# A change to a kernel

A Trainium2 kernel in raw Bass. Each change is traced through the code before it is run; then its result is given, and at the end why.

## The inputs

From the reference program:

~~~python
D_MODEL = 1024
BATCH = 1
SEQ = 256
DEPTH = 2
HEAD_DIM = 64
MIX_WIDTH = D_MODEL
N_HEADS_A = (MIX_WIDTH // 2) // (2 * HEAD_DIM)
DV_A = 2 * HEAD_DIM
N_HEADS_B = (MIX_WIDTH // 2) // HEAD_DIM
DILATED_PATTERNS = ((128, 1), (512, 4), (2048, 16))
N_HEADS_C = (MIX_WIDTH // 2) // HEAD_DIM
MOBA_BLOCK = 256
MOBA_TOPK = 3
MOBA_Q_CHUNK = 16
N_HEADS_D = (MIX_WIDTH // 2) // HEAD_DIM
FORGET_BIAS_INIT = 4.0
Q_BLOCK = 128
NUM_BUCKETS = 32
MAX_DISTANCE = 128
N_BIAS_HEADS = max(N_HEADS_A + N_HEADS_B, N_HEADS_C)
D_FF = -(-8 * D_MODEL // (3 * 256)) * 256
LN_EPS = 1e-5
DEEPNORM_ALPHA = (2 * DEPTH) ** 0.25
DEEPNORM_BETA = (8 * DEPTH) ** -0.25
ATTN_SCALE = HEAD_DIM ** -0.5
AB_SIZES = [N_HEADS_A * 2 * HEAD_DIM, N_HEADS_A * 2 * HEAD_DIM, N_HEADS_A * DV_A,
            N_HEADS_B * HEAD_DIM, N_HEADS_B * HEAD_DIM, N_HEADS_B * HEAD_DIM]
CD_SIZES = [N_HEADS_C * HEAD_DIM] * 3 + [N_HEADS_D * HEAD_DIM] * 3 + [N_HEADS_D]
IN_AB = sum(AB_SIZES)
NA_KH = 8
def setup_inputs(seed=0):
    out = dict(first_inputs(seed))
    for name, value in second_inputs(seed + 1).items():
        if name != "x":
            out[name + "_2"] = value
    return out
def setup_inputs(seed=0):
    import zlib
    import numpy as np
    out = dict(_drawn_inputs(seed))
    spreads = {}
    factors = {'b_ada': 3.955,
     'diff_subln_g': 8.0,
     'forget_b': 32.056,
     'b_ada_2': 2.797,
     'norm_g_2': 8.0,
     'qk_norm_g_2': 8.0,
     'na_rpb_2': 8.0,
     'wa_sink_2': 8.0}
    for name, (base, spread) in spreads.items():
        noise = np.random.default_rng([zlib.crc32(name.encode()), seed]).standard_normal(out[name].shape)
        drawn = base * np.exp(spread * noise) if base else spread * noise
        out[name] = jnp.asarray(drawn.astype(out[name].dtype))
    for name, factor in factors.items():
        out[name] = (out[name] * factor).astype(out[name].dtype)
    return out
~~~

## The kernel

This version passes the check below. Parts that the changes do not touch are left out, as marked.

~~~python
from contextlib import ExitStack
import numpy as np
import concourse.bass as bass
from concourse import mybir
F32 = mybir.dt.float32
F32R = mybir.dt.float32r
ALU = mybir.AluOpType
ACT = mybir.ActivationFunctionType
AX = mybir.AxisListType
P = 128
D = 1024
NT = D // P
T = 256
# ... lines 14 to 17 left out
CW = 256
KC = 8
PIECE = 2
SPLIT = 4
RAW = 4
# ... lines 23 to 32 left out
def shape_constants():
# ... lines 34 to 40 left out
    for kv in range(2):
        m = np.zeros((P, P), f)
        m[kv * HD + np.arange(P) % HD, np.arange(P)] = 1
        c[f"dup{kv}"] = m
# ... lines 45 to 77 left out
class Tally:
    def __init__(self, sem, credit=0):
        self.sem, self.total, self.credit = sem, credit, credit
    def take(self, n):
        at = self.total
        self.total += n
        return at
class At:
    def __init__(self, reg, u, unroll, n):
        self.reg, self.u, self.unroll, self.n = reg, u, unroll, n
    def __call__(self, f):
        first = f(self.u)
        if self.reg is None:
            return first
        steps = [f(self.u + self.unroll * k) for k in range(self.n)]
        by = steps[1] - steps[0]
        assert all(b - a == by for a, b in zip(steps, steps[1:])), steps
        return self.reg * by + first if by else first
def each(eng, lo, hi, unroll, body, chain=None, links=0):
    n = (hi - lo) // unroll
    if n < 2:
        for s in range(lo, hi):
            body(At(None, s, 1, 1))
        return
    with eng.Fori(0, n) as reg:
        if chain:
            chain.enter(reg, links)
        for u in range(unroll):
            body(At(reg, lo + u, unroll, n))
        if chain:
            chain.leave(n)
    for s in range(lo + n * unroll, hi):
        body(At(None, s, 1, 1))
class Chain:
    def __init__(self, eng, sem):
        self.eng, self.sem, self.k, self.reg, self.per = eng, sem, 0, None, 0
    def enter(self, reg, per):
        self.reg, self.per, self.start = reg, per, self.k
    def leave(self, n):
        assert self.k - self.start == self.per, (self.k - self.start, self.per)
        self.k, self.reg = self.start + n * self.per, None
    def link(self, ins):
        self.k += 1
        ins.then_inc(self.sem, 1)
        self.eng.wait_ge(self.sem, self.reg * self.per + self.k if self.reg is not None else self.k)
class Chunk:
    def __init__(self, n, kind, weight, k0, kt, c0, cw, order):
        self.n, self.kind, self.weight = n, kind, weight
        self.k0, self.kt, self.c0, self.cw, self.order = k0, kt, c0, cw, order
        self.pieces = []
class Piece:
    def __init__(self, g, chunk, k0, kt):
        self.g, self.chunk, self.k0, self.kt = g, chunk, k0, kt
class Stage:
    def __init__(self, kind, *, a_out=None, ada=None, bias=None, bias_in=None, chunks=None, diff=None,
                 first=None, gain=None, gain_b=None, gate=None, groups=None, h_wait=None, half=None, hidden=None,
                 hi=None, host=None, items=None, koff=None, ktile=None, last_ln=None, layer=None, hosted=None,
                 mm=None, n=None, name=None, nblk=None, normed=None, o_wait=None, out=None, pairs=None,
                 q_in=None, qoff=None, qtile=None, ready=None, rmm=None, ro=None, root=None, rows=None, sums=None, scale=None,
                 shift=None, silu=None, sink=None, sq=None, steps=None, take=None, unroll=None, vblk=None,
                 vcol=None, vrow=None, vw=None, what=None, x=None, x_out=None, a32=None):
        self.kind, self.a_out, self.ada, self.bias, self.bias_in = kind, a_out, ada, bias, bias_in
        self.chunks, self.diff, self.first, self.gain, self.gain_b = chunks, diff, first, gain, gain_b
        self.gate, self.groups, self.h_wait, self.half, self.hidden = gate, groups, h_wait, half, hidden
        self.hi, self.host, self.items, self.koff, self.ktile = hi, host, items, koff, ktile
        self.last_ln, self.layer, self.hosted, self.mm, self.n = last_ln, layer, hosted, mm, n
        self.name, self.nblk, self.normed, self.o_wait, self.out = name, nblk, normed, o_wait, out
        self.pairs, self.q_in, self.qoff, self.qtile, self.ready = pairs, q_in, qoff, qtile, ready
        self.rmm, self.ro, self.root, self.rows, self.sums, self.scale = rmm, ro, root, rows, sums, scale
        self.shift, self.silu, self.sink, self.sq, self.steps = shift, silu, sink, sq, steps
        self.take, self.unroll, self.vblk, self.vcol, self.vrow = take, unroll, vblk, vcol, vrow
        self.vw, self.what, self.x, self.x_out, self.a32 = vw, what, x, x_out, a32
class Group:
    def __init__(self, n, tally, done):
        self.n, self.tally, self.done = n, tally, done
class Item:
    def __init__(self, what, chunk, grp, host, n):
        self.what, self.chunk, self.grp, self.host, self.n = what, chunk, grp, host, n
class Rows:
# ... lines 157 to 164 stand in the diff
        _build(nc, ctx, a, c, out)
def _build(nc, ctx, a, c, out):
    def sem(name):
        return ctx.enter_context(nc.semaphore(name))
    def sb(name, shape, dt=F32):
        return ctx.enter_context(nc.sbuf_tensor(name, shape, dt))
    X = sb("X", [P, NT, 2 * T])
    HH = sb("H_hi", [P, NT, 2 * T], F32R)
    HL = sb("H_lo", [P, NT, 2 * T], F32R)
    RAWS = sb("raw_weights", [P, RAW, KC * CW])
    WH = sb("weight_hi", [P, SPLIT, PIECE * CW], F32R)
    WL = sb("weight_lo", [P, SPLIT, PIECE * CW], F32R)
# ... lines 177 to 192 left out
    ACC = sb("ada_partial", [P, 2, 2, CW])
# ... lines 194 to 204 left out
    def region(name, shape, dt=F32, at=None):
        size = 4 * int(np.prod(shape[1:]))
        if at is None:
# ... lines 208 to 254 left out
    landed = [sem(f"chunk_landed{i}") for i in range(RAW)]
# ... lines 256 to 290 left out
    W = {"ada": [a["w_ada"][0], a["w_ada"][1], a["w_ada_2"][0], a["w_ada_2"][1]]}
    counts = {"a": 0, "f": 0}
    def view(w):
        return w.rearrange("(t p) n -> p t n", p=P)
    def chunk(kind, w, k0, kt, c0, cw=CW, order=None):
        ch = Chunk(len(CHUNKS), kind, w, k0, kt, c0, cw, order)
        CHUNKS.append(ch)
        if kind == "g":
            for k in range(0, kt, PIECE):
                pc = Piece(len(PIECES), ch, k, min(PIECE, kt - k))
                PIECES.append(pc)
                ch.pieces.append(pc)
        else:
            ch.raw_order = counts[kind]
            counts[kind] += 1
        return ch
    def group(engine):
        tally = ev_act if engine == "act" else ev_dve
        g = Group(n=len(GROUPS), tally=tally, done=tally.take(1) + 1)
        GROUPS.append(g)
        return g
    ada_at = {"m": 0, "c": 0}
    ADA_CHUNKS = [24, 24, 36, 36]
    def ada_chunk():
        m, k = ada_at["m"], ada_at["c"]
        ch = chunk("a", view(W["ada"][m]), 0, KC, CW * k, order=(m, k))
        ADA.append(ch)
        ada_at["c"] += 1
        if ada_at["c"] == ADA_CHUNKS[m]:
            ada_at.update(m=m + 1, c=0)
        return ch
    PLAN = []
    state = {"q_in": 0, "normed": None}
    def add(kind, **k):
        now = dict(h_wait=h_ready.total, o_wait=o_done.total, a_out=len(ADA), x=x_ready.total,
                   bias_in=bias_in.total, last_ln=False)
        PLAN.append(Stage(kind, **{**now, **k}))
        return PLAN[-1]
    def ada_run(n):
        add("ada", chunks=[ada_chunk() for _ in range(n)])
    def mod(kind, ada, shift, scale, n, gain=None, gain_b=None, last_ln=False):
        s = add(kind, ada=ada, shift=shift, scale=scale, n=n, gain=gain, gain_b=gain_b, last_ln=last_ln)
# ... lines 333 to 336 left out
            if kind == "ln":
                s.mean, s.cen = mean_mm.take(1), centred.take(8)
        if kind == "ln":
            s.x_out = x_ready.take(1)
        if not last_ln:
            s.src = mod_src.take(8) if kind != "mod" else None
            s.hi, s.t2, s.h = (t.take(8) for t in (mod_hi, mod_t2, h_ready))
    def ffn(w_in, w_out, n, ada, gate, half, hosted, first):
# ... lines 345 to 378 stand in the diff
        state.update(q_in=st.done, normed=None)
    def attention(name, pairs, unroll, **k):
        s = add("attn", name=name, pairs=pairs, unroll=unroll, **state, **k)
        s.tper = 2 if s.diff else 4
        s.units, s.bias_in = 4 * pairs, bias_in.total
        s.q, s.v = q_staged.take(pairs), v_staged.take(pairs)
        s.sc, s.mx, s.ex = scores.take(s.units), nmax.take(s.units), exp_done.take(s.units)
        s.sk = sink_done.take(s.units) if s.sink else None
# ... lines 387 to 391 left out
                  bias=bias, out=lambda p: out_tile + p)
    def t5(h0):
        def bias(p, hh, qt):
            return "bias", T * (h0(p, hh)) + (P if qt == 0 else 0), P * (qt + 1)
        return bias
    add("setup")
    ada_run(8)
    mod("mod", 0, 0, 1, T)
# ... lines 400 to 436 stand in the diff
            root=qn_root.take(1), out=qn_out.take(13), rmm=rope_mm.take(7), ro=rope_out.take(7),
            q_in=state["q_in"], bias_in=bias_in.total)
        state["normed"] = (qn_out.total, rope_out.total)
        two = dict(diff=False, nblk=lambda qt: 4, qoff=0, koff=0, vblk=0, vrow=640)
        attention("neighbourhood", 4, 1, sink=None, qtile=lambda p: p, ktile=lambda p: p,
                  vcol=lambda p: P * p, vw=P,
                  bias=lambda p, hh, qt: ("bias", 512 * (2 * p + hh) + T * qt, T), out=lambda p: p, **two)
        attention("window", 4, 2, sink=(lambda p, hh: 8 * l + 2 * p + hh) if l == 0 else
                  (lambda p, hh: 8 + 2 * p + hh), qtile=lambda p: 4 + p, ktile=lambda p: 5 + p // 2,
                  vcol=lambda p: 512 + HD * (p // 2), vw=HD,
                  bias=lambda p, hh, qt: ("window", qt, T), out=lambda p: 4 + p, **two)
        if not last:
            one = dict(diff=False, nblk=lambda qt: 2, qoff=T, koff=T, vblk=2, vrow=640, bias=None)
            attention("context_a", 4, 1, sink=None, qtile=lambda p: p, ktile=lambda p: p,
                      vcol=lambda p: P * p, vw=P, out=lambda p: p, **one)
            attention("context_b", 4, 2, sink=lambda p, hh: 2 * p + hh, qtile=lambda p: 4 + p,
# ... lines 453 to 459 stand in the diff
    assert len(ADA) == sum(ADA_CHUNKS), len(ADA)
    for s, after in zip(PLAN, PLAN[1:] + [None]):
        s.hosted = after.a_out if after else len(ADA)
    def raw_ap(n, kt, cw):
        return RAWS[:, n % RAW, 0:kt * cw].rearrange("p (t n) -> p t n", t=kt)
    def wait_landed(eng, at, f):
        eng.wait_ge(landed[f(at.u).n % RAW], at(lambda s: 16 * (f(s).n // RAW + 1)))
    def wait_slot(eng, at, f):
        if f(at.u).n < RAW:
            return
        before = lambda s: CHUNKS[f(s).n - RAW]
        if before(at.u).kind == "g":
            eng.wait_ge(lo_done, at(lambda s: before(s).pieces[-1].g + 1))
# ... lines 473 to 479 stand in the diff
    block = ctx.enter_context(nc.Block())
    @block.sync
    def _(sp):
        def load(at, f):
            ch = f(at.u)
            wait_slot(sp, at, f)
            src = ch.weight[:, ch.k0:ch.k0 + ch.kt, bass.ds(at(lambda s: f(s).c0), ch.cw)]
            sp.dma_start(raw_ap(ch.n, ch.kt, ch.cw), src).then_inc(landed[ch.n % RAW], 16)
# ... lines 488 to 508 stand in the diff
                    load_one(ch)
            elif s.kind == "qkv":
                for it in s.items:
                    load_one(it.chunk)
                    if it.host:
                        load_one(it.host)
            elif s.kind == "ffn_in":
                ffn_in(s)
            elif s.kind == "proj":
                for g in s.groups:
                    for ch in g.chunks:
                        load_one(ch)
                    if g.host:
                        load_one(g.host)
        sp.wait_ge(out_cp, 4)
        sp.dma_start(out.rearrange("a (q p) d -> p (a q) d", p=P), OUTR[:, :, :]).then_inc(out_dma, 16)
        sp.wait_ge(out_dma, 16)
    @block.gpsimd
    def _(pool):
        chain = Chain(pool, pool_chain)
        def const(dst, src):
            pool.dma_start(dst, src).then_inc(const_in, 16)
        def setup():
            for t in credited:
                pool.sem_inc(t.sem, t.credit)
# ... lines 534 to 545 left out
            chain.link(pool.memset(RPB[:, :, :, :], 0.0))
# ... lines 547 to 580 left out
        def low(s):
# ... lines 582 to 589 left out
            each(pool, 0, 8, 2, tile)
        def ffn_in(s):
            def step(at):
                t = at(lambda k: 2 * k)
                pool.wait_ge(act_hi.sem, at(lambda k: s.hi + k + 1))
                pool.tensor_tensor(AL[:, bass.ds(t, 2), 0:s.n], T2[:, :, 0:s.n],
                                   AH[:, bass.ds(t, 2), 0:s.n].bitcast(F32), ALU.subtract
                                   ).then_inc(act_ready.sem, 1)
            each(pool, 0, 11, 1, step)
        def attn(s):
            vb = VB[:, 0:4 * s.vrow if s.vrow == 640 else 2 * s.vrow].rearrange("p (b n) -> p b n", n=s.vrow)
            nb = s.nblk(1)
            def pair(at):
                wait_apart(pool, scores.sem, at(lambda p: s.sc + 4 * p), pool_waited)
# ... lines 604 to 608 left out
                wait_apart(pool, pv_done.sem, at(lambda p: s.pv + p), pool_waited)
# ... lines 610 to 615 left out
            each(pool, 0, s.pairs, s.unroll, pair)
# ... lines 617 to 632 left out
    def _(pe):
        closed, one = {"at": 0}, At(None, 0, 1, 1)
# ... lines 635 to 640 left out
        def ada(at, f):
            if f(at.u).raw_order > closed["at"]:
                sum_rows(at, lambda s: ADA[f(s).raw_order - 1])
# ... lines 644 to 663 left out
        def features(at, f, grp, kt_all, k_base, xh, xl, n, width=2, left=None, ready=None):
            ch = f(at.u)
            for i, pc in enumerate(ch.pieces):
                pe.wait_ge(lo_done, at(lambda s: f(s).pieces[i].g + 1))
                wh = WH[:, pc.g % SPLIT, :].rearrange("p (t n) -> p t n", n=CW)
                wl = WL[:, pc.g % SPLIT, :].rearrange("p (t n) -> p t n", n=CW)
# ... lines 670 to 680 left out
        def tokens(ch, grp, n, col, cw, bank_of, at_col):
            def part(wh, wl, k, kk):
                for tt in range(n // P):
# ... lines 684 to 688 left out
                    ins = mm(o, lo, wh[:, k, col:col + cw], False, kk == KC - 1)
                return ins
            return part
        def modulated(last):
            return lambda kk: pe.wait_ge(h_ready.sem, last - NT + kk + 1)
        def qkv(s):
            for it in s.items:
                ch, grp = it.chunk, it.grp
                ready = modulated(s.ready) if it is s.items[0] else None
                if it.what[0] == "forget":
                    close(s.hosted)
                    wait_landed(pe, one, lambda _: ch)
                    pe.wait_ge(ada_out, s.hosted)
                    w = raw_ap(ch.n, KC, 8)
                    for k in range(KC):
                        mm(B_ADA[0:8, 0:T], w[:, k, :], HH[:, k, 0:T].bitcast(F32), k == 0, False)
                        ins = mm(B_ADA[0:8, 0:T], w[:, k, :], HL[:, k, 0:T].bitcast(F32), False, k == KC - 1)
                    ins.then_inc(forget_used, 1)
                    continue
                wait_bank(one, lambda _: grp)
                pair = PAIR[grp.n % 2]
                if it.what[0] == "v":
                    part = tokens(ch, grp, s.n, 0, CW, lambda tt: pair[tt // 2], lambda tt: CW * (tt % 2))
                    features(one, lambda _: ch, grp, KC, 0, HH, HL, s.n, 0, part)
                elif it.what[0] == "kv":
                    part = tokens(ch, grp, s.n, P, P, lambda tt: pair[1], lambda tt: P * tt)
                    features(one, lambda _: ch, grp, KC, 0, HH, HL, s.n, 1, part)
                else:
                    features(one, lambda _: ch, grp, KC, 0, HH, HL, it.n, ready=ready)
                if it.host:
                    ada(one, lambda _: it.host)
            close(s.hosted)
        def ffn_in(s):
            def step(at, ready=None):
# ... lines 723 to 735 stand in the diff
            if not s.hidden:
                pe.wait_ge(o_done.sem, s.ready)
            def hidden(kk):
                if kk % 2 == 0:
                    pe.wait_ge(act_ready.sem, s.ready - NF // 2 + kk // 2 + 1)
            def two(at):
                for b in range(2):
                    grp = lambda k: s.groups[2 * k + b]
                    wait_bank(at, lambda k: grp(k).grp)
                    for j in range(len(grp(0).chunks)):
                        features(at, lambda k: grp(k).chunks[j], grp(at.u).grp, kt, KC * j, xh, xl, s.n,
                                 ready=hidden if s.hidden and at.u == 0 and b == 0 else None)
                    if grp(at.u).host:
                        ada(at, lambda k: grp(k).host)
            for k in range(2):
                two(At(None, k, 1, 1))
            close(s.hosted)
# ... lines 753 to 804 left out
        def qk_norm(s):
            for i, (t, w) in enumerate(s.items):
# ... lines 807 to 811 left out
            for i, (t, w) in enumerate(s.items):
# ... lines 813 to 822 left out
            for kv in range(2):
                mm(BANK[kv][:, :], dup[kv][:, :], KB[:, 4, :], True, True).then_inc(rope_mm.sem, 1)
        def attn(s):
# ... lines 826 to 853 left out
            each(pe, 0, s.pairs, s.unroll, pair)
# ... lines 855 to 861 left out
        for s in PLAN:
            if s.kind == "setup":
                setup()
            elif s.kind == "ada":
                for ch in s.chunks:
                    ada(one, lambda _, ch=ch: ch)
                close(s.hosted)
            elif s.kind in ("ln", "rms"):
                stats(s)
            elif s.kind == "qkv":
                qkv(s)
# ... lines 873 to 886 left out
    def ahead(at, f, split, late):
# ... lines 888 to 890 left out
        if PIECES[p.g + SPLIT].chunk.n - p.chunk.n > RAW:
            late.append(p.g + SPLIT)
# ... lines 893 to 895 left out
    def _(act):
        chain = Chain(act, act_chain)
        late = list(range(SPLIT))
        one = At(None, 0, 1, 1)
        def split(at, f):
            p = f(at.u)
            ch = p.chunk
            wait_landed(act, at, lambda s: f(s).chunk)
            act.wait_ge(piece_used.sem, at(lambda s: f(s).g + 1))
            act.activation(WH[:, p.g % SPLIT, 0:p.kt * CW].rearrange("p (t n) -> p t n", n=CW),
                           raw_ap(ch.n, ch.kt, CW)[:, p.k0:p.k0 + p.kt, :], ACT.Copy).then_inc(hi_done, 1)
# ... lines 907 to 953 left out
        def modulate(s):
            act.wait_ge(ada_out, s.a_out)
            ad = AD[s.ada]
            def tile(at):
# ... lines 958 to 960 left out
                wait_apart(act, h_ready.sem, at(lambda k: s.h + k - 1), act_waited)
# ... lines 962 to 969 left out
            each(act, 0, 8, 2, tile)
        def qkv(s):
            for it in s.items:
                if it.what[0] == "forget":
                    continue
                for p in it.chunk.pieces:
                    ahead(one, lambda _: p, split, late)
                used(one, lambda _: it.chunk.pieces[-1])
                pair, kind, n = PAIR[it.grp.n % 2], it.what[0], it.n
                if kind in "qk":
                    dst, t = (QB if kind == "q" else KB), it.what[1]
                    for j in range(2):
                        ins = act.activation(dst[:, t + j, 0:n], pair[j][:, 0:n], ACT.Copy,
                                             scale=SCALE if s.first and kind == "q" else 1.0)
                elif kind == "v":
                    row = D if s.first else 640
                    v = VB[:, 0:n // P * row].rearrange("p (b n) -> p b n", n=row)
                    for j in range(n // T):
                        ins = act.activation(v[:, 2 * j:2 * j + 2, it.what[1]:it.what[1] + CW],
                                             pair[j][:, :].rearrange("p (b n) -> p b n", b=2), ACT.Copy)
                else:
                    v = VB[:, :].rearrange("p (b n) -> p b n", n=640)
                    act.activation(KB[:, 4, :], pair[0][:, :], ACT.Copy)
                    ins = act.activation(v[:, :, 512:640], pair[1][:, :].rearrange("p (b n) -> p b n", b=4),
                                         ACT.Copy)
                ins.then_inc(ev_act.sem, 1)
        def ffn_in(s):
            n = s.n
            def hidden_hi(at):
                t = at(lambda k: 2 * k)
                wait_apart(act, act32.sem, at(lambda k: s.a32 + k + 1), act_waited)
                act.activation(AH[:, bass.ds(t, 2), 0:n], T2[:, :, 0:n], ACT.Copy).then_inc(act_hi.sem, 1)
            def step(at):
                gg = s.steps[at.u].gg
                for i in range(KC // PIECE):
                    ahead(at, lambda k: s.steps[k].g.pieces[i], split, late)
                used(at, lambda k: s.steps[k].g.pieces[-1])
                act.wait_ge(act32.sem, at(lambda k: s.a32 + k))
                act.activation(T1[:, 0, 0:n], PAIR[gg.n % 2][0][:, 0:n], ACT.Silu)
                act.activation(T1[:, 1, 0:n], PAIR[gg.n % 2][1][:, 0:n], ACT.Silu).then_inc(silu_g.sem, 1)
                act.wait_ge(silu_g.sem, at(lambda k: s.silu + k + 1))
                act.sem_inc(ev_act.sem, 1)
# ... lines 1012 to 1018 stand in the diff
                for ch in g.chunks:
                    for p in ch.pieces:
                        ahead(one, lambda _: p, split, late)
        def sub_norm(s):
            act.wait_ge(o_done.sem, s.o_wait)
            for t in range(4):
                if t >= 2:
                    act.wait_ge(sub_mm, t - 1)
# ... lines 1027 to 1032 left out
        def forget_bias(s):
# ... lines 1034 to 1037 left out
            chain.link(act.activation(FD_ABS, FD_ABS, ACT.Exp, scale=-1.0))
            act.activation(FD_ABS, FD_ABS, ACT.Ln, bias=1.0).then_inc(fg_exp, 1)
        def qk_norm(s):
            act.wait_ge(ev_act.sem, s.q_in)
            for i, (t, w) in enumerate(s.items):
# ... lines 1043 to 1049 left out
        def attn(s):
            def pair(at):
                for hh in range(2):
                    for qt in range(2):
# ... lines 1054 to 1056 left out
                        wait_apart(act, turned.sem, at(lambda p: s.tu + s.tper * (p - 1) + back + 1), act_waited)
# ... lines 1058 to 1068 left out
            each(act, 0, s.pairs, s.unroll, pair)
        for s in PLAN:
            if s.kind == "setup":
                setup()
            elif s.kind == "ada":
# ... lines 1074 to 1079 left out
            elif s.kind == "qkv":
                qkv(s)
# ... lines 1082 to 1098 left out
    def _(dve):
        chain = Chain(dve, dve_chain)
        late = list(range(SPLIT))
        closed = {"at": 0, "read": 0}
        one = At(None, 0, 1, 1)
        def split(at, f):
            p = f(at.u)
            ch = p.chunk
            dve.wait_ge(hi_done, at(lambda s: f(s).g + 1))
            dve.tensor_tensor(WL[:, p.g % SPLIT, 0:p.kt * CW].rearrange("p (t n) -> p t n", n=CW),
                              raw_ap(ch.n, ch.kt, CW)[:, p.k0:p.k0 + p.kt, :],
                              WH[:, p.g % SPLIT, 0:p.kt * CW].rearrange("p (t n) -> p t n", n=CW).bitcast(F32),
# ... lines 1111 to 1117 left out
        def ada(at, f):
            ch = f(at.u)
            nv = 1 if ch.order[0] < 2 else 2
            if ch.raw_order > closed["at"] + 1:
                columns(at, lambda s: ADA[f(s).raw_order - 2])
            wait_landed(dve, at, f)
            w = raw_ap(ch.n, KC, CW)
            if ch.raw_order >= 2:
                dve.wait_ge(ada_sum, at(lambda s: f(s).raw_order - 1))
            for k in range(KC):
                for v in range(nv):
                    acc = ACC[:, ch.raw_order % 2, v, :]
                    i = k if ch.order[0] < 2 else 8 + 2 * k + v
                    if k == 0:
                        ins = dve.tensor_scalar(acc, w[:, k, :], SILU_C[:, i:i + 1], None, ALU.mult)
                    else:
                        ins = dve.scalar_tensor_tensor(out=acc, in0=w[:, k, :], scalar=SILU_C[:, i:i + 1], in1=acc,
                                                       op0=ALU.mult, op1=ALU.add)
                if k < KC - 1:
                    chain.link(ins)
            ins.then_inc(ada_used, 1)
        def ahead_of(at, f, host=None):
            for i in range(len(f(at.u).pieces)):
                if host and i == len(f(at.u).pieces) - 2:
                    ada(at, host)
                ahead(at, lambda k: f(k).pieces[i], split, late)
# ... lines 1144 to 1147 left out
        def columns(at, f):
# ... lines 1149 to 1161 left out
            closed["read"] = max(closed["read"], f(at.u + at.unroll * (at.n - 1)).raw_order + 1)
        def setup():
# ... lines 1164 to 1172 left out
            chain.link(dve.tensor_copy(E_COLS[:, :], b0[:, 376:385]))
# ... lines 1174 to 1180 left out
            chain.link(ins)
# ... lines 1182 to 1189 left out
            chain.link(dve.tensor_tensor(LPROD[:, :, :], pairs[:, :, 0, :], pairs[:, :, 1, :], ALU.mult))
# ... lines 1191 to 1194 left out
            chain.link(ins)
            dve.sem_inc(region_free, 1)
# ... lines 1197 to 1200 left out
        def norm(s):
            n, ad = s.n, AD[s.ada]
            rms = s.kind == "rms"
            if rms:
                g = G_COLS[:, s.gain:s.gain + 8][:, :, None].broadcast_to([P, 8, 2])
                chain.link(dve.tensor_tensor(GS[:, :, :], ad[:, 8 * s.scale:8 * s.scale + 8, :], g, ALU.mult))
# ... lines 1207 to 1212 left out
            if s.kind != "mod":
                dve.wait_ge(rstd_sq.sem, s.rstd + 1)
                chain.link(dve.reciprocal(RB[:, 0:n], RB[:, 0:n]))
            linked = s.kind == "ln"
            def tile(at):
                par, t = at.u % 2, at(lambda k: k)
                x = flat(X[:, bass.ds(t, 1), 0:n])
                if s.kind != "mod":
# ... lines 1221 to 1225 left out
                    else:
                        chain.link(ins)
# ... lines 1228 to 1236 left out
                    src = T1[:, par, cols] if rms else flat(X[:, bass.ds(t, 1), cols])
                    sc = GS[:, bass.ds(t, 1), v] if rms else ad[:, bass.ds(at(lambda k: 8 * s.scale + k), 1), v]
                    sh = ad[:, bass.ds(at(lambda k: 8 * s.shift + k), 1), v]
                    ins = dve.tensor_scalar(flat(HH[:, bass.ds(t, 1), cols]), src, sc, sh, ALU.mult, ALU.add)
                ins.then_inc(mod_hi.sem, 1)
            each(dve, 0, 8, 2, tile, chain if linked else None, 2)
            if s.kind == "ln":
                dve.drain().then_inc(x_ready.sem, 1)
# ... lines 1245 to 1252 stand in the diff
                pair = PAIR[s.steps[at.u].ug.n % 2]
                for j in range(2):
                    ins = dve.tensor_tensor(T2[:, j, 0:n], T1[:, j, 0:n], pair[j][:, 0:n], ALU.mult)
                ins.then_inc(act32.sem, 1)
                dve.wait_ge(act32.sem, at(lambda k: s.a32 + k + 1))
# ... lines 1258 to 1264 stand in the diff
            close(s.hosted)
        def proj(s):
            n, ad = s.n, AD[s.ada]
            for m, g in enumerate(s.groups):
                for ch in g.chunks:
                    ahead_of(one, lambda _: ch, (lambda _: g.host) if g.host and ch is g.chunks[-1] else None)
                used(one, lambda _: g.chunks[-1].pieces[-1])
                pair = PAIR[g.grp.n % 2]
                if m == 0 and s.half:
                    chain.link(dve.tensor_scalar(GS[:, :, :], ad[:, 8 * s.gate:8 * s.gate + 8, :], 0.5, None, ALU.mult))
                if s.first:
# ... lines 1276 to 1278 left out
                    chain.link(ins)
# ... lines 1280 to 1289 left out
                chain.link(ins)
                dve.sem_inc(g.grp.tally.sem, 1)
            dve.sem_inc(x_ready.sem, 1)
            close(s.hosted)
        def sub_norm():
            for t in range(4):
                dve.wait_ge(sub_rt, t + 1)
                o, r = OF[:, t, :], T2[:, t % 2, 0:T]
                chain.link(dve.reciprocal(r, r))
                chain.link(dve.scalar_tensor_tensor(out=o, in0=o, scalar=E_COLS[:, 0:1], in1=r, op0=ALU.mult,
                                                    op1=ALU.mult))
                chain.link(dve.tensor_copy(HH[:, t, 0:T], o))
                dve.tensor_tensor(HL[:, t, 0:T], o, HH[:, t, 0:T].bitcast(F32), ALU.subtract).then_inc(sub_out, 1)
        def forget_bias(s):
# ... lines 1304 to 1309 left out
            chain.link(dve.drain())
            chain.link(dve.tensor_tensor(FD_MIN, FD_MIN, FD_ABS, ALU.subtract))
# ... lines 1312 to 1314 left out
            chain.link(dve.tensor_copy(CUMT[:, :, :], B_T[0][:, 0:16].rearrange("p (q h) -> p q h", q=2)))
# ... lines 1316 to 1325 left out
        def qk_norm(s):
            dve.wait_ge(bias_in.sem, s.bias_in)
            blocks = BT[:, :].rearrange("p (b k) -> p b k", k=T)
            chain.link(dve.tensor_tensor(blocks, blocks, NEIGH[:, None, :].broadcast_to([P, 16, T]), ALU.add))
            dve.wait_ge(qn_root.sem, s.root + 1)
            dve.reciprocal(RB[0:26, :], RB[0:26, :]).then_inc(qn_rstd, 1)
            for i, (t, w) in enumerate(s.items):
# ... lines 1333 to 1338 left out
            for r in range(5):
# ... lines 1340 to 1342 left out
                chain.link(dve.tensor_tensor(x, x, COS[:, :], ALU.mult))
                dve.tensor_tensor(x, x, T1[:, r % 2, 0:T], ALU.add).then_inc(rope_out.sem, 1)
            for kv in range(2):
                dve.wait_ge(rope_mm.sem, s.rmm + 6 + kv)
                dve.tensor_copy(KB[:, 5 + kv, :], BANK[kv][:, :]).then_inc(rope_out.sem, 1)
        def attn(s):
            dve.wait_ge(bias_in.sem, s.bias_in)
            links = 0
            def pair(at):
                k0 = chain.k
                for hh in range(2):
                    for qt in range(2):
                        j, nk = 2 * hh + qt, P * s.nblk(qt)
                        dve.wait_ge(scores.sem, at(lambda p: s.sc + 4 * p + j + 1))
                        if s.bias:
# ... lines 1358 to 1360 left out
                            chain.link(dve.tensor_tensor(BANK[j][:, 0:w], BANK[j][:, 0:w], b, ALU.add))
                        ins = dve.tensor_reduce(NM[:, j:j + 1], BANK[j][:, 0:nk], AX.X, ALU.max, negate=True)
                        if s.sink:
                            chain.link(ins)
# ... lines 1365 to 1368 left out
                for hh in range(2):
                    for qt in range(2):
# ... lines 1371 to 1373 left out
                        for jj in ((qt, j) if s.diff else (j,)):
                            dve.wait_ge(exp_done.sem, at(lambda p: s.ex + 4 * p + jj + 1))
                            if s.sink:
                                dve.wait_ge(sink_done.sem, at(lambda p: s.sk + 4 * p + jj + 1))
                                chain.link(dve.tensor_tensor(RS[:, jj:jj + 1], RS[:, jj:jj + 1], ES[:, jj:jj + 1],
                                                             ALU.add))
                            chain.link(dve.reciprocal(RI[:, jj:jj + 1], RS[:, jj:jj + 1]))
                        p1 = PR[:, j, 0:nk]
                        if s.diff:
                            p0 = PR[:, qt, 0:nk]
                            chain.link(dve.tensor_scalar(p1, p1, RI[:, j:j + 1], LAM[:, 4:5], ALU.mult, ALU.mult))
# ... lines 1385 to 1390 left out
                if s.diff:
                    dve.tensor_copy(OF[:, at.u, :] if at.reg is None else
                                    flat(OF[:, bass.ds(at(lambda p: p), 1), :]), B_STAT[:, 0:T]
                                    ).then_inc(o_done.sem, 1)
                else:
# ... lines 1396 to 1398 left out
                    chain.link(dve.tensor_copy(hi, B_STAT[:, 0:T]))
                    dve.tensor_tensor(lo, B_STAT[:, 0:T], hi.bitcast(F32), ALU.subtract).then_inc(o_done.sem, 1)
            per = (4 if s.bias else 0) + (4 if s.sink else 0) + 4 + (4 if s.sink else 0) + (2 if s.diff else 1)
            each(dve, 0, s.pairs, s.unroll, pair, chain, per * s.unroll)
        for s in PLAN:
            if s.kind == "setup":
                setup()
            elif s.kind == "ada":
                for ch in s.chunks:
                    ada(one, lambda _, ch=ch: ch)
                close(s.hosted)
# ... lines 1410 to 1413 left out
            elif s.kind == "qkv":
                for it in s.items:
                    ahead_of(one, lambda _: it.chunk, (lambda _: it.host) if it.host else None)
                    if it is s.items[-2] and s.items[-1].grp is None:
                        close(s.hosted)
                close(s.hosted)
# ... lines 1420 to 1435 left out
_INS = ["x", "c", "rel_bias", "w_ada", "b_ada", "ln_g", "ln_b", "w_in_ab", "diff_lambda", "diff_subln_g",
        "w_in_cd", "forget_b", "w_o", "w_ffn_in", "w_ffn_out", "c_2", "ctx_2", "c_ctx_2", "w_ada_2", "b_ada_2",
        "norm_g_2", "w_ffn_up_2", "w_ffn_down_2", "w_in_2", "w_out_2", "qk_norm_g_2", "na_rpb_2", "wa_sink_2"]
def kernel(**inputs):
# ... lines 1440 to 1447 left out
    for name, v in shape_constants().items():
# ... lines 1449 to 1455 left out
~~~

## The check

Each version is built for the chip and then run in the instruction-level simulator with its race detector on. The run must end, and the outputs must be finite and agree with the reference within bounds. A version can fail by a data race, a semaphore race, a deadlock, NaN or inf, wrong values, a read of memory that it has not written, or a refusal by the build. The simulator fills memory that was never written with NaN and refuses most reads of bytes that still belong to an earlier tile.

## Change 1, to the kernel above

~~~diff
--- before.py
+++ after.py
@@ -157,8 +157,8 @@
     def __init__(self, chunks, host, grp):
         self.chunks, self.host, self.grp = chunks, host, grp
 class Step:
-    def __init__(self, g, u, hosts, gg, ug):
-        self.g, self.u, self.hosts, self.gg, self.ug = g, u, hosts, gg, ug
+    def __init__(self, g, u, host, gg, ug):
+        self.g, self.u, self.host, self.gg, self.ug = g, u, host, gg, ug
 def build(nc, a, c, out):
     ctx = ExitStack()
     with ctx:
@@ -345,34 +345,32 @@
         steps, host, before = [], hosted, len(ADA)
         for s in range(NF // 2):
             g = chunk("g", view(w_in), 0, KC, CW * s)
-            h1 = ada_chunk() if host else None
+            a1 = ada_chunk() if host else None
             u = chunk("g", view(w_in), 0, KC, DFF + CW * s)
-            h2 = ada_chunk() if host else None
-            steps.append(Step(g=g, u=u, hosts=[h1, h2] if host else [None, None],
-                               gg=group("act"), ug=group("dve")))
+            steps.append(Step(g=g, u=u, host=a1, gg=group("act"), ug=group("dve")))
         add("ffn_in", n=n, steps=steps, silu=silu_g.take(11), a32=act32.take(11), hi=act_hi.take(11),
             ready=act_ready.take(11), host=host, a_out=before)
         groups, before = [], len(ADA)
         for m in range(4):
             cs = [chunk("g", view(w_out), k, min(KC, NF - k), CW * m) for k in range(0, NF, KC)]
-            groups.append(Rows(chunks=cs, host=ada_chunk() if host and ada_at["m"] < 4 else None,
+            groups.append(Rows(chunks=cs, host=ada_chunk() if host and m < 3 else None,
                                grp=group("dve")))
         add("proj", n=n, groups=groups, ada=ada, gate=gate, half=half, hidden=True, first=first,
             ready=act_ready.total, x_out=x_ready.take(1), a_out=before)
     def w_out(w, n, ada, gate, first, hosted):
         before = len(ADA)
-        groups = [Rows(chunks=[chunk("g", view(w), 0, KC, CW * m)], host=ada_chunk() if hosted else None,
+        groups = [Rows(chunks=[chunk("g", view(w), 0, KC, CW * m)], host=ada_chunk() if m < hosted else None,
                        grp=group("dve")) for m in range(4)]
         add("proj", n=n, groups=groups, ada=ada, gate=gate, half=False, hidden=False, first=first,
             ready=o_done.total, x_out=x_ready.take(1), a_out=before)
-    def qkv(w, items, n, every, q_n):
+    def qkv(w, items, n, hosted, q_n):
         st = add("qkv", n=n, items=[], ready=h_ready.total, first=n == T)
         for c0, what in items:
             if what[0] == "forget":
                 st.items.append(Item(what=what, chunk=chunk("f", view(w), 0, KC, c0, 8), grp=None, host=None, n=n))
             else:
                 ch = chunk("g", view(w), 0, KC, c0)
-                host = ada_chunk() if every and len(st.items) % every == every - 1 else None
+                host = ada_chunk() if len(st.items) < hosted else None
                 st.items.append(Item(what=what, chunk=ch, grp=group("act"), host=host,
                                      n=q_n if what[0] == "q" else n))
         st.done = ev_act.total
@@ -400,37 +398,37 @@
     qkv(a["w_in_ab"][0],
         [(0, ("q", 0)), (256, ("q", 2)), (512, ("k", 0)), (768, ("k", 2)), (1024, ("v", 0)), (1280, ("v", 256)),
          (1536, ("q", 4)), (1792, ("q", 6)), (2048, ("k", 4)), (2304, ("k", 6)), (2560, ("v", 512)),
-         (2816, ("v", 768))], T, 1, T)
+         (2816, ("v", 768))], T, 12, T)
     add("bias", what="t5", rows=(0, 12), take=bias_in.take(32))
     causal_heads("differential", 0, 0, 0, 0, t5(lambda p, hh: p), diff=True)
     add("sub_norm")
     causal_heads("dilated", 4, 4, 512, 4, t5(lambda p, hh: 4 + 2 * p + hh))
-    w_out(a["w_o"][0], T, 0, 2, True, True)
+    w_out(a["w_o"][0], T, 0, 2, True, 4)
     mod("ln", 0, 3, 4, T, gain=0, gain_b=32)
     ffn(a["w_ffn_in"][0], a["w_ffn_out"][0], T, 0, 5, False, True, True)
     mod("ln", 1, 0, 1, T, gain=8, gain_b=40)
     qkv(a["w_in_cd"][0],
         [(0, ("q", 0)), (256, ("q", 2)), (512, ("k", 0)), (768, ("k", 2)), (1024, ("v", 0)), (1280, ("v", 256)),
          (1536, ("q", 4)), (1792, ("q", 6)), (2048, ("k", 4)), (2304, ("k", 6)), (2560, ("v", 512)),
-         (2816, ("v", 768)), (3072, ("forget",))], T, 2, T)
+         (2816, ("v", 768)), (3072, ("forget",))], T, 7, T)
     add("bias", what="t5", rows=(12, 8), take=bias_in.take(32))
     causal_heads("moba", 0, 0, 0, 0, t5(lambda p, hh: 2 * p + hh))
     add("forget_bias")
     causal_heads("forget", 4, 4, 512, 4,
                  lambda p, hh, qt: ("bias", 512 * (2 * p + hh) + T * qt, P * (qt + 1)))
-    w_out(a["w_o"][1], T, 1, 2, True, False)
+    w_out(a["w_o"][1], T, 1, 2, True, 3)
     mod("ln", 1, 3, 4, T, gain=16, gain_b=48)
-    ffn(a["w_ffn_in"][1], a["w_ffn_out"][1], T, 1, 5, False, False, True)
+    ffn(a["w_ffn_in"][1], a["w_ffn_out"][1], T, 1, 5, False, True, True)
     mod("ln", 1, 0, 0, T, gain=24, gain_b=56, last_ln=True)
     for l in range(DEPTH):
         last = l == DEPTH - 1
         n = 2 * T
         mod("rms", 2 + l, 0, 1, n, gain=64 + 24 * l)
-        ffn(a["w_ffn_up_2"][l, 0], a["w_ffn_down_2"][l, 0], n, 2 + l, 2, True, not last, False)
+        ffn(a["w_ffn_up_2"][l, 0], a["w_ffn_down_2"][l, 0], n, 2 + l, 2, True, True, False)
         mod("rms", 2 + l, 3, 4, n, gain=64 + 24 * l + 8)
         qkv(a["w_in_2"][l],
             [(0, ("q", 0)), (256, ("q", 2)), (512, ("q", 4)), (768, ("q", 6)), (1024, ("k", 0)),
-             (1280, ("k", 2)), (1536, ("v", 0)), (1792, ("v", 256)), (2048, ("kv",))], n, 0 if last else 1, T if last else n)
+             (1280, ("k", 2)), (1536, ("v", 0)), (1792, ("v", 256)), (2048, ("kv",))], n, 8, T if last else n)
         add("bias", what="na", layer=l, take=bias_in.take(16 * 37))
         tiles = [(i, 2 * T) for i in (12, 8, 9, 10, 11)] + [(i, T if last else n) for i in (4, 5, 6, 7, 0, 1, 2, 3)]
         add("qk_norm", layer=l, items=tiles, sq=qn_sq.take(13), sums=qn_sums.take(13), mm=qn_mm.take(13),
@@ -453,7 +451,7 @@
                       ktile=lambda p: 5 + p // 2, vcol=lambda p: 512 + HD * (p // 2), vw=HD,
                       out=lambda p: 4 + p, **one)
         n2 = T if last else 2 * T
-        w_out(a["w_out_2"][l], n2, 2 + l, 5, False, not last)
+        w_out(a["w_out_2"][l], n2, 2 + l, 5, False, 0)
         mod("rms", 2 + l, 6, 7, n2, gain=64 + 24 * l + 16)
         ffn(a["w_ffn_up_2"][l, 1], a["w_ffn_down_2"][l, 1], n2, 2 + l, 8, True, not last, False)
     add("finish")
@@ -473,7 +471,11 @@
         else:
             eng.wait_ge(ada_used if before(at.u).kind == "a" else forget_used,
                         at(lambda s: before(s).raw_order + 1))
-    act_waited, pool_waited = sem("act_waited"), sem("pool_waited")
+        if at.reg is not None:
+            eng.sem_inc(sp_waited, 1)
+    def unroll(s):
+        return 4 if s.host else 2
+    act_waited, pool_waited, sp_waited = sem("act_waited"), sem("pool_waited"), sem("sp_waited")
     def wait_apart(eng, on, value, count):
         eng.wait_ge(on, value)
         eng.sem_inc(count, 1)
@@ -488,21 +490,15 @@
         def load_one(ch):
             load(At(None, 0, 1, 1), lambda s: ch)
         def ffn_in(s):
-            parts = 2 if not s.host else 4
             def step(at):
                 load(at, lambda k: s.steps[k].g)
                 if s.host:
-                    load(at, lambda k: s.steps[k].hosts[0])
+                    load(at, lambda k: s.steps[k].host)
                 load(at, lambda k: s.steps[k].u)
-                if s.host:
-                    load(at, lambda k: s.steps[k].hosts[1])
             step(At(None, 0, 1, 1))
-            if not s.host:
-                step(At(None, 1, 1, 1))
-                each(sp, 2, 10, 2, step)
-                step(At(None, 10, 1, 1))
-            else:
-                each(sp, 1, 11, RAW // parts, step)
+            step(At(None, 1, 1, 1))
+            each(sp, 2, 10, unroll(s), step)
+            step(At(None, 10, 1, 1))
         for s in PLAN:
             if s.kind == "ada":
                 for ch in s.chunks:
@@ -723,13 +719,11 @@
                 wait_bank(at, lambda k: s.steps[k].gg)
                 features(at, lambda k: s.steps[k].g, s.steps[at.u].gg, KC, 0, HH, HL, s.n, ready=ready)
                 if s.host:
-                    ada(at, lambda k: s.steps[k].hosts[0])
+                    ada(at, lambda k: s.steps[k].host)
                 wait_bank(at, lambda k: s.steps[k].ug)
                 features(at, lambda k: s.steps[k].u, s.steps[at.u].ug, KC, 0, HH, HL, s.n)
-                if s.host:
-                    ada(at, lambda k: s.steps[k].hosts[1])
             step(At(None, 0, 1, 1), modulated(s.h_wait))
-            each(pe, 1, 11, 1, step)
+            each(pe, 1, 11, unroll(s), step)
             close(s.hosted)
         def proj(s):
             xh, xl, kt = (AH, AL, NF) if s.hidden else (HH, HL, NT)
@@ -1012,7 +1006,7 @@
                 for i in range(KC // PIECE):
                     ahead(at, lambda k: s.steps[k].u.pieces[i], split, late)
                 hidden_hi(at)
-            each(act, 0, 10, 1 if s.host else 2, step)
+            each(act, 0, 10, unroll(s), step)
             step(At(None, 10, 1, 1))
         def proj(s):
             for g in s.groups:
@@ -1245,8 +1239,8 @@
         def ffn_in(s):
             n = s.n
             def step(at):
-                ahead_of(at, lambda k: s.steps[k].g, (lambda k: s.steps[k].hosts[0]) if s.host else None)
-                ahead_of(at, lambda k: s.steps[k].u, (lambda k: s.steps[k].hosts[1]) if s.host else None)
+                ahead_of(at, lambda k: s.steps[k].g, (lambda k: s.steps[k].host) if s.host else None)
+                ahead_of(at, lambda k: s.steps[k].u)
                 used(at, lambda k: s.steps[k].u.pieces[-1])
                 dve.wait_ge(silu_g.sem, at(lambda k: s.silu + k + 1))
                 dve.wait_ge(act_ready.sem, at(lambda k: s.ready + k))
@@ -1258,7 +1252,8 @@
                 dve.sem_inc(ev_dve.sem, 1)
             if s.host:
                 step(At(None, 0, 1, 1))
-                each(dve, 1, 10, 1, step, chain, 2 * (KC - 1))
+                step(At(None, 1, 1, 1))
+                each(dve, 2, 10, unroll(s), step, chain, unroll(s) * (KC - 1))
             else:
                 each(dve, 0, 10, 2, step)
             step(At(None, 10, 1, 1))
~~~

### Trace

1. Inventory, in diff order.
   - `Step`: `hosts` becomes `host`.
   - `ffn`: one ada chunk per step, placed between g and u. In the proj groups, a host only for `m < 3`.
   - `w_out`: host if `m < hosted`.
   - `qkv`: hosts on the first `hosted` items.
   - Calls: qkv 12, w_out 4, ffn, qkv 7, w_out 3, ffn hosted; then per layer ffn hosted, qkv 8, w_out 0, and ffn hosted if not last.
   - `wait_slot`: `sp_waited` is incremented inside loops. New `unroll(s)`, 4 or 2.
   - SP: peels steps 0, 1 and 10. PE: unroll 4 or 2 from step 1. ACT: 4 or 2 from step 0. DVE: hosted peels 0 and 1, then unroll 4 with chain length `unroll(s) * (KC - 1)`.
   - Touched: RAWS slots, WH/WL slots, ACC, PAIR banks, landed, lo_done, ada_used, ada_sum.

2. Does the ada total meet `assert len(ADA) == sum(ADA_CHUNKS)`, that is 24+24+36+36 = 120? Running count: setup 8, qkv 20, w_out 24, ffn 11+3 gives 38, qkv 45, w_out 48, ffn 62. Layer 0: ffn 76, qkv 84, w_out 84, ffn 98. Layer 1: ffn 112, qkv 120, w_out 120, last ffn 120. The assert holds.

3. Is every ada vector complete before it is read? One vector is 1024 columns, four chunks.
   - Matrix 0: gate 2 needs 12 and 20 exist; shift/scale 3, 4 need 20 and 24 exist; gate 5 needs 24.
   - Matrix 1 (base 24): 0, 1 need 32, have 38; gate 2 needs 36, have 45; 3, 4 need 44, have 48; gate 5 needs 48, have 48.
   - Matrix 2 (base 48): 0, 1 need 56, have 62; gate 2 needs 60, and 62 were there before this ffn; 3, 4 need 68, have 76; gate 5 needs 72, have 84; 6, 7 need 80, have 84; gate 8 needs 84, have 84.
   - Matrix 3 (base 84): 0, 1 need 92, have 98; gate 2 needs 96, have 98; 3, 4 need 104, have 112; the rest need 120, have 120 after the qkv.
   
   The tightest cases are equalities. `a_out` is the count at the stage's start, and `close(s.hosted)` ends the previous hosting stage, so none is short.

4. Can a rolled loop cross from one matrix to another? That would break the weight handle, `nv` and the AD target, all fixed from `at.u`. The ffn_in hosts are 24–34 (m=1), 48–58 (m=2), 62–72 (m=2), 84–94 (m=3) and 98–108 (m=3). No stage crosses. With lag, PE sums `raw_order - 1` starting at step 1, which is the stage's own step 0. DVE does `raw_order - 2` starting at step 2, again step 0. Both stay inside the matrix.

5. Does the first-trip condition agree with the peeling? At the stage start `closed["at"]` is 24. PE: step 0 tests 24 > 24, false; step 1 tests 25 > 24, true, and the loop starts at 1. DVE: step 0 tests 24 > 25, false; step 1 tests 25 > 25, false; step 2 tests 26 > 25, true, and the loop starts at 2. Each rolled body has a uniform condition; the second DVE peel is what makes that so.

6. Slot arithmetic. A hosted step has 3 chunks, so unroll 4 advances 12 chunks; 12 mod RAW is 0, and the `landed` threshold moves by 16·3 = 48 per trip. Pieces advance 32 per trip, 0 mod SPLIT. `raw_order` advances 4, keeping ACC parity. Groups advance 8, keeping the PAIR choice. Unhosted unroll 2: 4 chunks, 16 pieces, 4 groups, all congruent.

7. Trip coverage. SP `each(sp, 2, 10, 4)`: two trips, 2–5 and 6–9, then 10. PE `each(pe, 1, 11, 4)`: n=2, 1–8, then 9 and 10 static. ACT `each(act, 0, 10, 4)`: 0–7, then 8, 9 static, then 10. DVE: 0, 1, then 2–9, then 10. Unhosted PE: n=5, steps 1–10. Each engine does 0..10 once.

8. Is `wait_slot` uniform in SP's loop? For g(s), n−4 is u(s−2); for a(s), it is g(s−1); for u(s), it is a(s−1). At s=2 these are u(0), g(1), a(1), all in the stage, with kinds g, g, a on every trip. At s=1, g would reach the previous stage, and that step is static. Thresholds move by 32 pieces or by 4 ada orders, linear.

9. Could loads and splits block each other? DVE's `ahead_of` g(s) splits u(s), and performs ada(s) at i=2. u(s) needs a(s−1) consumed, done in the previous step. g(s+1) needs u(s−1) split, done in ahead_of g(s−1). a(s+1) needs g(s) split, done in ahead_of u(s−1). ada(s) waits `ada_sum >= raw_order - 1`, the sum of step s−2, which PE issues in step s−1 between g and u. DVE has already passed `used(... u.pieces[-1])` of step s−1, behind that sum. No cycle shows.

10. Proj without a host at m=3: the order is c0 c1 c2 a d0 d1 d2 e0. e0 reuses a's slot, waiting ada_used of a, consumed in group 2. Piece c1[3] maps ahead to d0[0], three chunks on, below the `> RAW` late limit. The DVE test `if g.host and ch is g.chunks[-1]` skips group 3. Nothing is stranded.

11. The forget item. PE closes and waits `ada_out >= s.hosted`, 45. DVE closes after `s.items[-2]`, item 11. Hosts sit on items 0–6. B_ADA is then free by the same close.

12. Chain assertion on DVE. Each ada links KC−1 = 7 times regardless of `nv`. The earlier version had two ada calls per trip and 14 links, so `columns` and the evacuation contributed none. Now four ada calls give 28 = 4·7. The assertion in `leave` holds.

13. ACC reuse at one host per step: ada(r) overwrites ACC[r%2] after the sum of r−2 is in, by the wait in step 9. The DMA into a raw slot follows `ada_used`, incremented by the last DVE instruction reading the slot. No overlap opens.

14. New names and semaphores. `unroll` in `_build` is shadowed only by `attention`'s parameter, which is intended there. `sp_waited` is created before the engine bodies run; no printed line waits on it, so its increments cannot satisfy a wrong wait. `Stage.host` is the ffn boolean, so `unroll(s)` yields 4 or 2. Both printed users of `hosts` in PE and DVE are converted, as is SP's.

15. Hosting now lasts into layer 1. It needs SILU_C and ACC kept until then. ACC is a plain `sb` allocation. The lines placing SILU_C and AD are left out; matrix chunks are written no earlier than before, and no printed line overwrites them.

16. Weighing. No fault was found. The riskiest new access is the rolled DVE ada in slot `ch.n % RAW` with its two-chunk lag; it is closed by the 12-chunk stride, the peel of steps 0 and 1, and `ada_sum >= raw_order - 1`. Residual risk lies in omitted `sum_rows`, `columns` and `close`, and in register use by the larger loops. The forecast is that the version passes.

Verdict before the run: it passes the check (chance of passing: 84 in 100).

### Result

The version passed the check.

## Why change 1 passed

A near version deadlocked:

~~~text
DeadlockException: Deadlock detected!
simulate(): machine quiescent with 15 timeline(s) still parked — deadlock:
  Core 0: PE waits for DVE, DVE waits for ACT, ACT waits for PE.
  The program has branches, so an instruction said to be still to come may never run.
  Core 0: PE is stuck at I-3602 (Matmult, kernel.py:630): ada_out (Sem109) is 23 and must be >= 24. DVE I-22181 (TensorTensor, kernel.py:1153) adds 1 on each pass of its loop, and DVE is stuck in that loop at I-22146; 79 more instructions would add to it.
[cut]
~~~

From that version to this one:

~~~diff
--- before.py
+++ after.py
@@ -399,10 +399,10 @@
         [(0, ("q", 0)), (256, ("q", 2)), (512, ("k", 0)), (768, ("k", 2)), (1024, ("v", 0)), (1280, ("v", 256)),
          (1536, ("q", 4)), (1792, ("q", 6)), (2048, ("k", 4)), (2304, ("k", 6)), (2560, ("v", 512)),
-         (2816, ("v", 768))], T, 9, T)
+         (2816, ("v", 768))], T, 12, T)
     add("bias", what="t5", rows=(0, 12), take=bias_in.take(32))
     causal_heads("differential", 0, 0, 0, 0, t5(lambda p, hh: p), diff=True)
     add("sub_norm")
     causal_heads("dilated", 4, 4, 512, 4, t5(lambda p, hh: 4 + 2 * p + hh))
-    w_out(a["w_o"][0], T, 0, 2, True, 3)
+    w_out(a["w_o"][0], T, 0, 2, True, 4)
     mod("ln", 0, 3, 4, T, gain=0, gain_b=32)
     ffn(a["w_ffn_in"][0], a["w_ffn_out"][0], T, 0, 5, False, True, True)
@@ -452,5 +452,5 @@
                       out=lambda p: 4 + p, **one)
         n2 = T if last else 2 * T
-        w_out(a["w_out_2"][l], n2, 2 + l, 5, False, 1 if last else 3)
+        w_out(a["w_out_2"][l], n2, 2 + l, 5, False, 0)
         mod("rms", 2 + l, 6, 7, n2, gain=64 + 24 * l + 16)
         ffn(a["w_ffn_up_2"][l, 1], a["w_ffn_down_2"][l, 1], n2, 2 + l, 8, True, not last, False)
@@ -472,7 +472,9 @@
             eng.wait_ge(ada_used if before(at.u).kind == "a" else forget_used,
                         at(lambda s: before(s).raw_order + 1))
+        if at.reg is not None:
+            eng.sem_inc(sp_waited, 1)
     def unroll(s):
         return 4 if s.host else 2
-    act_waited, pool_waited = sem("act_waited"), sem("pool_waited")
+    act_waited, pool_waited, sp_waited = sem("act_waited"), sem("pool_waited"), sem("sp_waited")
     def wait_apart(eng, on, value, count):
         eng.wait_ge(on, value)
@@ -1251,5 +1253,6 @@
             if s.host:
                 step(At(None, 0, 1, 1))
-                each(dve, 1, 10, unroll(s), step, chain, unroll(s) * (KC - 1))
+                step(At(None, 1, 1, 1))
+                each(dve, 2, 10, unroll(s), step, chain, unroll(s) * (KC - 1))
             else:
                 each(dve, 0, 10, 2, step)
~~~

The most breakable place is the lag test in DVE's `ada`: `if ch.raw_order > closed["at"] + 1:`. It is evaluated once per unrolled body, on `f(at.u)`, and decides for every trip whether `columns` is emitted. With `closed["at"]` 24, steps 0 and 1 give 24 and 25 > 25, both false, and step 2 gives 26 > 25, true. The second `step(At(None, 1, 1, 1))` before `each(dve, 2, 10, ...)` keeps the false case out of the loop.

The near version rolled from 1. Its hosting (8 + 9 + 3) started the first ffn at 20. Step 1 tested 21 > 21, so its body had no `columns` and the second trip reused it as step 5. Steps 2, 3 and 4 raised `ada_out` to 21, 22 and 23; step 5 (order 25) should have handled chunk 23 and did not. The message matches: `ada_out (Sem109) is 23 and must be >= 24`, with PE waiting for DVE, DVE for ACT and ACT for PE. PE's exact wait is in left-out lines.

The 9/3 hosting also made that loop cross from matrix 0 to 1 at order 24, a separate wrong-weight risk (not run alone). What `sp_waited` prevents is likewise not run alone. The deciding rule comes from the code.

On a chip. No chip run of this version is shown, and a pass in the simulator leaves that open.

The trace in hindsight. The forecast was right. Step 5 decided it: it found that the second DVE peel makes the body's condition uniform. Step 4 closed the matrix crossing.

Step 15 is false: "matrix chunks are written no earlier than before". The old kernel had 8+12+4+26+6 = 56 chunks by the end of the second ffn; the new one has 62, so orders 56 to 61 come earlier.

Step 3 is false in "the rest need 120": gate 5 needs 108, shift/scale 6 and 7 need 116, and only gate 8 needs 120.

Step 9 omitted PE's dependence on `ada_out`, the edge that closed the near version's cycle. Steps 12 and 15 leaned on the left-out `columns` and placement lines. The pass settles both doubts for the simulator.

To carry over. When a loop with a lagged action guarded by a build-time test on `at.u` is unrolled further, or its body takes fewer of the counted items per step (here one ada chunk instead of two), check that every unrolled position gives the same answer on its first and later trips, and peel the steps that do not.
